# Start-up loads, the first input tile's split, and the input sum of squares of the hybrid decoder step

A Trainium2 kernel in Tile, reviewed for correctness before it was run.

## The reference

~~~python
import jax, jax.numpy as jnp
from jax import lax
import numpy as np
D_MODEL = 1024
BATCH = 1
SEQ = 512
DEPTH = 1
DEC_BATCH = 8
DEC_SEQ = 8
PAST_LEN = 4096
PAGE_SIZE = 128
POOL_WINDOWS = (2, 4, 8, 16)
N_POOL_GROUPS = len(POOL_WINDOWS)
D_POOL = D_MODEL // 2
POOL_GROUP = D_POOL // N_POOL_GROUPS
POOL_BUF = max(POOL_WINDOWS) - 1
D_RNN = D_MODEL
N_RNN_BLOCKS = 8
RNN_BLOCK = D_RNN // N_RNN_BLOCKS
RNN_CONV = 4
RG_C = 8.0
N_HEADS = 4
HEAD_DIM = 128
D_Q = N_HEADS * HEAD_DIM
N_MEM = 256
D_MIX = D_POOL + D_RNN + D_Q
N_BRANCH = 3
D_FF = 3 * D_MODEL
FFN_CONV = 3
EPS = 1e-6
kernel_name = "hybrid_pool_rglru_memxattn_decoder_step"
def rmsnorm(x, g):
    xf = x.astype(jnp.float32)
    y = xf * lax.rsqrt(jnp.mean(xf * xf, axis=-1, keepdims=True) + EPS)
    return (y * g.astype(jnp.float32)).astype(x.dtype)
def causal_dwconv(u, buf, w, b):
    k = w.shape[0]
    t = u.shape[1]
    ext = jnp.concatenate([buf.astype(u.dtype), u], axis=1)
    y = b
    for j in range(k):
        y = y + ext[:, j:j + t] * w[j]
    return y, ext[:, -(k - 1):]
def pool_mixer(u, buf, pos0, w_grp, scale):
    B, T, _ = u.shape
    ext = jnp.concatenate([buf.astype(u.dtype), u], axis=1)
    cs = jnp.cumsum(ext.astype(jnp.float32), axis=1)
    cs = jnp.pad(cs, ((0, 0), (1, 0), (0, 0)))
    pos = pos0 + jnp.arange(T, dtype=jnp.int32)
    outs = []
    for g, w in enumerate(POOL_WINDOWS):
        sl = slice(g * POOL_GROUP, (g + 1) * POOL_GROUP)
        win = cs[:, POOL_BUF + 1:POOL_BUF + 1 + T, sl] - cs[:, POOL_BUF + 1 - w:POOL_BUF + 1 - w + T, sl]
        cnt = jnp.minimum(pos + 1, w).astype(jnp.float32)[None, :, None]
        outs.append(win / cnt)
    d = (jnp.concatenate(outs, axis=-1) - u.astype(jnp.float32)).reshape(B, T, N_POOL_GROUPS, POOL_GROUP)
    y = jnp.einsum('btgc,gcd->btgd', d, w_grp.astype(jnp.float32)).reshape(B, T, D_POOL)
    y = y * scale.astype(jnp.float32)
    return y.astype(u.dtype), ext[:, -POOL_BUF:]
def _lin_combine(c1, c2):
    a1, b1 = c1
    a2, b2 = c2
    return a1 * a2, a2 * b1 + b2
def rglru(u, conv_buf, h0, conv_w, conv_b, w_a, b_a, w_x, b_x, lam):
    xc, new_conv = causal_dwconv(u, conv_buf, conv_w, conv_b)
    B, T, _ = xc.shape
    xf = xc.astype(jnp.float32)
    xb = xf.reshape(B, T, N_RNN_BLOCKS, RNN_BLOCK)
    r = jax.nn.sigmoid(jnp.einsum('btnc,ncd->btnd', xb, w_a.astype(jnp.float32)).reshape(B, T, D_RNN) + b_a.astype(jnp.float32))
    i = jax.nn.sigmoid(jnp.einsum('btnc,ncd->btnd', xb, w_x.astype(jnp.float32)).reshape(B, T, D_RNN) + b_x.astype(jnp.float32))
    log_a = -RG_C * r * jax.nn.softplus(-lam.astype(jnp.float32))
    a = jnp.exp(log_a)
    beta = jnp.sqrt(-jnp.expm1(2.0 * log_a))
    bterm = beta * (i * xf)
    bterm = bterm.at[:, 0].add(a[:, 0] * h0.astype(jnp.float32))
    _, h = lax.associative_scan(_lin_combine, (a, bterm), axis=1)
    return h.astype(u.dtype), new_conv, h[:, -1].astype(h0.dtype)
def mem_kv(mem, g_mem, w_k, w_v):
    B = mem.shape[0]
    mn = rmsnorm(mem, g_mem)
    k = (mn @ w_k).reshape(B, N_MEM, N_HEADS, HEAD_DIM)
    v = (mn @ w_v).reshape(B, N_MEM, N_HEADS, HEAD_DIM)
    return k, v
def cross_attn(q, k, v):
    s = jnp.einsum('bthd,bmhd->bhtm', q.astype(jnp.float32), k.astype(jnp.float32)) * (HEAD_DIM ** -0.5)
    p = jax.nn.softmax(s, axis=-1)
    o = jnp.einsum('bhtm,bmhd->bthd', p, v.astype(jnp.float32))
    return o.astype(q.dtype)
def layer(h, m_k, m_v, pool_buf, rnn_buf, rnn_h0, ffn_buf, pos0, lw):
    B, T, _ = h.shape
    xn = rmsnorm(h, lw['g_mix'])
    z = xn @ lw['w_in']
    u_pool = z[..., :D_POOL]
    u_rnn = z[..., D_POOL:D_POOL + D_RNN]
    q = z[..., D_POOL + D_RNN:].reshape(B, T, N_HEADS, HEAD_DIM)
    gates = jax.nn.sigmoid((xn @ lw['w_gate'] + lw['b_gate']).astype(jnp.float32)).reshape(B, T, N_BRANCH, D_MODEL)
    y_pool, new_pool = pool_mixer(u_pool, pool_buf, pos0, lw['pool_w'], lw['pool_scale'])
    y_rnn, new_rnn_buf, new_h = rglru(u_rnn, rnn_buf, rnn_h0, lw['rnn_conv_w'], lw['rnn_conv_b'],
                                      lw['rnn_wa'], lw['rnn_ba'], lw['rnn_wx'], lw['rnn_bx'], lw['rnn_lambda'])
    y_attn = cross_attn(q, m_k, m_v).reshape(B, T, D_Q)
    merged = (gates[:, :, 0] * (y_pool @ lw['w_br_pool']).astype(jnp.float32)
              + gates[:, :, 1] * (y_rnn @ lw['w_br_rnn']).astype(jnp.float32)
              + gates[:, :, 2] * (y_attn @ lw['w_br_attn']).astype(jnp.float32)).astype(h.dtype)
    h = h + merged @ lw['w_out']
    xn2 = rmsnorm(h, lw['g_ffn'])
    gv = xn2 @ lw['w_up']
    g_pre, val = gv[..., :D_FF], gv[..., D_FF:]
    g_conv, new_ffn = causal_dwconv(g_pre, ffn_buf, lw['ffn_conv_w'], lw['ffn_conv_b'])
    h = h + (jax.nn.gelu(g_conv) * val) @ lw['w_down']
    return h, new_pool, new_rnn_buf, new_h, new_ffn
def setup_inputs(seed: int = 0) -> dict:
    key = jax.random.key(seed)
    ks = iter(jax.random.split(key, 40))
    def nrm(shape, scale):
        return jax.random.normal(next(ks), shape, jnp.float32) * scale
    u = jax.random.uniform(next(ks), (DEPTH, D_RNN), jnp.float32, minval=0.9, maxval=0.999)
    a0 = u ** (1.0 / RG_C)
    rnn_lambda = jnp.log(a0) - jnp.log1p(-a0)
    return {
        'x_prompt': nrm((BATCH, SEQ, D_MODEL), 1.0),
        'x_sample': nrm((DEC_BATCH, DEC_SEQ, D_MODEL), 1.0),
        'mem_prompt': nrm((BATCH, N_MEM, D_MODEL), 1.0),
        'cache_mem_k': nrm((DEPTH, DEC_BATCH, N_MEM, N_HEADS, HEAD_DIM), 1.0),
        'cache_mem_v': nrm((DEPTH, DEC_BATCH, N_MEM, N_HEADS, HEAD_DIM), 1.0),
        'state_pool': nrm((DEPTH, DEC_BATCH, POOL_BUF, D_POOL), 1.0),
        'state_rnn_conv': nrm((DEPTH, DEC_BATCH, RNN_CONV - 1, D_RNN), 1.0),
        'state_rnn_h': nrm((DEPTH, DEC_BATCH, D_RNN), 0.5),
        'state_ffn_conv': nrm((DEPTH, DEC_BATCH, FFN_CONV - 1, D_FF), 1.0),
        'g_mix': 1.0 + nrm((DEPTH, D_MODEL), 0.05),
        'w_in': nrm((DEPTH, D_MODEL, D_MIX), D_MODEL ** -0.5),
        'w_gate': nrm((DEPTH, D_MODEL, N_BRANCH * D_MODEL), D_MODEL ** -0.5),
        'b_gate': nrm((DEPTH, N_BRANCH * D_MODEL), 0.01),
        'pool_w': nrm((DEPTH, N_POOL_GROUPS, POOL_GROUP, POOL_GROUP), POOL_GROUP ** -0.5),
        'pool_scale': 1.0 + nrm((DEPTH, D_POOL), 0.1),
        'rnn_conv_w': nrm((DEPTH, RNN_CONV, D_RNN), RNN_CONV ** -0.5),
        'rnn_conv_b': nrm((DEPTH, D_RNN), 0.01),
        'rnn_wa': nrm((DEPTH, N_RNN_BLOCKS, RNN_BLOCK, RNN_BLOCK), RNN_BLOCK ** -0.5),
        'rnn_ba': nrm((DEPTH, D_RNN), 0.01),
        'rnn_wx': nrm((DEPTH, N_RNN_BLOCKS, RNN_BLOCK, RNN_BLOCK), RNN_BLOCK ** -0.5),
        'rnn_bx': nrm((DEPTH, D_RNN), 0.01),
        'rnn_lambda': rnn_lambda,
        'g_mem': 1.0 + nrm((DEPTH, D_MODEL), 0.05),
        'w_k': nrm((DEPTH, D_MODEL, D_Q), D_MODEL ** -0.5),
        'w_v': nrm((DEPTH, D_MODEL, D_Q), D_MODEL ** -0.5),
        'w_br_pool': nrm((DEPTH, D_POOL, D_MODEL), D_POOL ** -0.5),
        'w_br_rnn': nrm((DEPTH, D_RNN, D_MODEL), D_RNN ** -0.5),
        'w_br_attn': nrm((DEPTH, D_Q, D_MODEL), D_Q ** -0.5),
        'w_out': nrm((DEPTH, D_MODEL, D_MODEL), D_MODEL ** -0.5),
        'g_ffn': 1.0 + nrm((DEPTH, D_MODEL), 0.05),
        'w_up': nrm((DEPTH, D_MODEL, 2 * D_FF), D_MODEL ** -0.5),
        'ffn_conv_w': nrm((DEPTH, FFN_CONV, D_FF), FFN_CONV ** -0.5),
        'ffn_conv_b': nrm((DEPTH, D_FF), 0.01),
        'w_down': nrm((DEPTH, D_FF, D_MODEL), D_FF ** -0.5),
        'g_final': 1.0 + nrm((D_MODEL,), 0.05),
    }
def reference(x_prompt, x_sample, mem_prompt, cache_mem_k, cache_mem_v, state_pool, state_rnn_conv,
              state_rnn_h, state_ffn_conv, g_mix, w_in, w_gate, b_gate, pool_w, pool_scale,
              rnn_conv_w, rnn_conv_b, rnn_wa, rnn_ba, rnn_wx, rnn_bx, rnn_lambda, g_mem, w_k, w_v,
              w_br_pool, w_br_rnn, w_br_attn, w_out, g_ffn, w_up, ffn_conv_w, ffn_conv_b, w_down, g_final):
    Bp = x_prompt.shape[0]
    hp = x_prompt
    hs = x_sample
    p_pool, p_rconv, p_rh, p_fconv, p_mk, p_mv = [], [], [], [], [], []
    s_pool, s_rconv, s_rh, s_fconv = [], [], [], []
    for l in range(DEPTH):
        lw = {
            'g_mix': g_mix[l], 'w_in': w_in[l], 'w_gate': w_gate[l], 'b_gate': b_gate[l],
            'pool_w': pool_w[l], 'pool_scale': pool_scale[l],
            'rnn_conv_w': rnn_conv_w[l], 'rnn_conv_b': rnn_conv_b[l], 'rnn_wa': rnn_wa[l], 'rnn_ba': rnn_ba[l],
            'rnn_wx': rnn_wx[l], 'rnn_bx': rnn_bx[l], 'rnn_lambda': rnn_lambda[l],
            'w_br_pool': w_br_pool[l], 'w_br_rnn': w_br_rnn[l], 'w_br_attn': w_br_attn[l], 'w_out': w_out[l],
            'g_ffn': g_ffn[l], 'w_up': w_up[l], 'ffn_conv_w': ffn_conv_w[l], 'ffn_conv_b': ffn_conv_b[l],
            'w_down': w_down[l],
        }
        mk, mv = mem_kv(mem_prompt, g_mem[l], w_k[l], w_v[l])
        hp, npool, nrc, nrh, nfc = layer(
            hp, mk, mv,
            jnp.zeros((Bp, POOL_BUF, D_POOL), x_prompt.dtype),
            jnp.zeros((Bp, RNN_CONV - 1, D_RNN), x_prompt.dtype),
            jnp.zeros((Bp, D_RNN), state_rnn_h.dtype),
            jnp.zeros((Bp, FFN_CONV - 1, D_FF), x_prompt.dtype),
            0, lw)
        p_pool.append(npool); p_rconv.append(nrc); p_rh.append(nrh); p_fconv.append(nfc)
        p_mk.append(mk); p_mv.append(mv)
        hs, spool, src, srh, sfc = layer(
            hs, cache_mem_k[l], cache_mem_v[l], state_pool[l], state_rnn_conv[l], state_rnn_h[l],
            state_ffn_conv[l], PAST_LEN, lw)
        s_pool.append(spool); s_rconv.append(src); s_rh.append(srh); s_fconv.append(sfc)
    y_prompt = rmsnorm(hp, g_final)
    y_sample = rmsnorm(hs, g_final)
    return (y_prompt, y_sample,
            jnp.stack(p_pool), jnp.stack(p_rconv), jnp.stack(p_rh), jnp.stack(p_fconv),
            jnp.stack(p_mk), jnp.stack(p_mv),
            jnp.stack(s_pool), jnp.stack(s_rconv), jnp.stack(s_rh), jnp.stack(s_fconv))
_drawn_inputs = setup_inputs
def setup_inputs(seed=0):
    import zlib
    import numpy as np
    out = dict(_drawn_inputs(seed))
    spreads = {}
    factors = {'b_gate': 26.537, 'rnn_ba': 22.51, 'rnn_bx': 8.0, 'ffn_conv_b': 8.0}
    for name, (base, spread) in spreads.items():
        noise = np.random.default_rng([zlib.crc32(name.encode()), seed]).standard_normal(out[name].shape)
        drawn = base * np.exp(spread * noise) if base else spread * noise
        out[name] = __import__('jax').numpy.asarray(drawn.astype(out[name].dtype))
    for name, factor in factors.items():
        out[name] = (out[name] * factor).astype(out[name].dtype)
    return out
~~~

## The kernel before

This version passed the check below.

Parts that the change does not touch are left out, as marked.

~~~python
from contextlib import ExitStack
import concourse.bass as bass
import concourse.tile as tile
from concourse import mybir
from concourse._compat import with_exitstack
from concourse.masks import make_identity
F32 = mybir.dt.float32
F32R = mybir.dt.float32r
AF = mybir.ActivationFunctionType
ALU = mybir.AluOpType
AX = mybir.AxisListType
PSUM = bass.MemoryType.PSUM
P = 128
NP_ = 512
NS = 64
T = NP_ + NS
TH = T // 2
KD = 8
NFF = 24
NH = 4
NB = 8
MEM = 256
EPS = 1e-6
UW = 612
RW = 600
PW = 720
PN = 711
NFB = 4
NGR = NFF // NFB
NPRE = 4
OPT = {"pool_add": "DDDD", "gx": "D", "ylo": "P", "ixc": "P", "hp": 100, "ahead": 2, "sq": 3, "madd": "P", "hpw": 100}
NUY, NUG, NUS, NUE = 16, 13, 1, 15
C_GMIX, C_GMEM, C_GFFN, C_GFIN = 0, 8, 16, 24
C_PSC = 32
C_RCW = 36
C_RCB = 68
C_BA, C_BX, C_LAM = 76, 84, 92
C_BG = 100
C_FCW = 124
C_FCB = 196
NPAR = 220
@with_exitstack
def tile_hybrid_decoder_step(ctx: ExitStack, tc: tile.TileContext, A: dict):
    nc = tc.nc
    cst = ctx.enter_context(tc.tile_pool(name="cst", bufs=1))
    sm = ctx.enter_context(tc.tile_pool(name="sm", bufs=2))
    ux = ctx.enter_context(tc.tile_pool(name="ux", bufs=4))
    wp = ctx.enter_context(tc.tile_pool(name="wp", bufs=3))
    mix = ExitStack()
    ua = mix.enter_context(tc.tile_pool(name="ua", bufs=1))
    ue = mix.enter_context(tc.tile_pool(name="ue", bufs=NUE))
    mc = mix.enter_context(tc.tile_pool(name="mc", bufs=1))
    psp = mix.enter_context(tc.tile_pool(name="psp", bufs=3, space=PSUM))
    right = {"side": "right", "reuse_waits": "tile"}
    phase = ExitStack()
    pp = phase.enter_context(tc.tile_pool(name="pp", bufs=2, **right))
    FF = {}
    uid, cur = [0], [""]
    def nm(p):
        uid[0] += 1
        return f"{p}{uid[0]}{cur[0]}"
    def unit_of(tag, bufs):
        def al(w=T, dt=F32):
            return ua.tile([P, T], dt, tag=tag, name=nm(tag), bufs=bufs)[:, :w]
        return al
    ty, tg, ts_ = unit_of("y", NUY), unit_of("g", NUG), unit_of("s", NUS)
    def xu(tag, shape, dt=F32R):
        return ux.tile([P] + shape, dt, tag=tag, name=nm(tag))
    def te(w=UW, dt=F32):
        if FF:
            return FF["v"].tile([P, T], dt, tag="v", name=nm("v"))[:, :w]
        return ue.tile([P, UW], dt, tag="e", name=nm("e"))[:, :w]
    def ps():
        return psp.tile([P, 2, 512], F32, tag="ps", name=nm("ps"))
    def eng(c):
        return nc.gpsimd if c == "P" else nc.vector
    def pq():
        if FF:
            return FF["d"].tile([P, 2, 512], F32, tag="d", name=nm("pd"))[:, 0, :]
        return psp.tile([P, 512], F32, tag="pq", name=nm("pq"), bufs=2)
    def f(ap):
        return ap.bitcast(F32)
    def v2(t):
        return t.rearrange("p (a b) -> p a b", a=2)
    def w2(ap):
        return ap if len(ap.shape) == 2 else ap.rearrange("p a b -> p (a b)")
    def sview(t, c0, sw, nb=NB):
        return t[:, c0 : c0 + nb * sw].rearrange("p (b c) -> p b c", b=nb)
    def split_to(hi, lo, src):
        nc.scalar.activation(hi, src, AF.Copy)
        nc.vector.tensor_tensor(lo, src, f(hi), ALU.subtract)
    def split(src, w=T, al=None):
        al = al or ty
        hi, lo = al(w, F32R), al(w, F32R)
        split_to(hi, lo, src)
        return hi, lo
    sched = make_schedule()
    seq = [k for op in sched for k in op_weights(op)]
    def weight_ap(k):
        n, i = k
        return w2(A[n][i])
    class Weights:
        ahead, dma_ahead = 2, 2
        def __init__(self):
            self.raw, self.hl, self.nr, self.ns, self.i = {}, {}, 0, 0, 0
        def load_to(self, i):
            while self.nr <= min(i, len(seq) - 1):
                ap = weight_ap(seq[self.nr])
                w = ap.shape[1]
                t = wp.tile([P, 1024], F32, tag="raw", name=nm("wr"), bufs=2)
                for c in self.parts(self.nr, w):
                    nc.sync.dma_start(t[:, c], ap[:, c])
                self.raw[self.nr] = t[:, :w]
                self.nr += 1
        @staticmethod
        def parts(i, w):
            return tuple(slice(c, c + 256) for c in range(0, 1024, 256)) if i == 0 else (slice(0, w),)
        def first(self):
            t = wp.tile([P, 1024], F32, tag="raw", name=nm("wr"), bufs=2)
            hi = wp.tile([P, 1024], F32R, tag="hi", name=nm("wh"))
            lo = wp.tile([P, 1024], F32R, tag="lo", name=nm("wl"))
            ap = weight_ap(seq[0])
            self.nr = self.ns = 1
            self.hl[0] = (hi, lo)
            for c in self.parts(0, 1024):
                nc.sync.dma_start(t[:, c], ap[:, c])
                split_to(hi[:, c], lo[:, c], t[:, c])
                yield
        def split_to(self, i):
            while self.ns <= min(i, len(seq) - 1):
                self.load_to(self.ns)
                r = self.raw.pop(self.ns)
                w = r.shape[1]
                hi = wp.tile([P, 1024], F32R, tag="hi", name=nm("wh"))[:, :w]
                lo = wp.tile([P, 1024], F32R, tag="lo", name=nm("wl"))[:, :w]
                for c in self.parts(self.ns, w):
                    split_to(hi[:, c], lo[:, c], r[:, c])
                self.hl[self.ns] = (hi, lo)
                self.ns += 1
        def get(self, key):
            i = self.i
            assert seq[i] == key, (seq[i], key)
            self.i += 1
            self.split_to(i)
            out = self.hl.pop(i)
            self.load_to(i + self.dma_ahead)
            if i < 2:
                self.split_to(i + 1)
            elif key[0] == "w_out":
                self.split_to(i + OPT["ahead"])
            else:
                with tc.high_priority(offset=OPT["hp"]):
                    self.split_to(i + OPT["ahead"])
            return out
    W = Weights()
    H288 = (slice(0, 288), slice(288, 576))
    HPS = (slice(0, 256), slice(256, 576))
    def mm3(out, w, xs, halves, first=True, last=True):
        wh, wl = w
        K = len(xs)
        for k in range(K):
            xh, xl = xs[k]
            ks = slice(k * P, (k + 1) * P)
            for i, (a, b) in enumerate(((wh, xh), (wh, xl), (wl, xh))):
                for c, hs in enumerate(halves):
                    nc.tensor.matmul(
                        out[:, c, : hs.stop - hs.start],
                        a[:, ks],
                        b[:, hs],
                        start=(first and k == 0 and i == 0),
                        stop=(last and k == K - 1 and i == 2),
                    )
    def wmm(key, xs, halves):
        w = W.get(key)
        p_ = ps()
        mm3(p_, w, xs, halves)
        return p_
    par = cst.tile([P, NPAR], F32, name="par")
    st_pool = mc.tile([P, 4, NB, 15], F32, name="st_pool")
    st_rnn = mc.tile([P, NB, NB, 3], F32, name="st_rnn")
    st_h = mc.tile([P, NB, NB], F32, name="st_h")
    st_ffn = cst.tile([P, NFF, NB, 2], F32, name="st_ffn")
    so_pool = mc.tile([P, 4, 9, 15], F32, name="so_pool")
    so_rnn = mc.tile([P, NB, 9, 3], F32, name="so_rnn")
    so_h = mc.tile([P, NB, 9], F32, name="so_h")
    so_ffn = cst.tile([P, NFF, 9, 2], F32, name="so_ffn")
    ident = cst.tile([P, P], F32, name="ident")
    ones = cst.tile([P, 1], F32, name="ones")
    dmy = cst.tile([P, 1], F32, name="dmy")
    lam = cst.tile([P, 8], F32, name="lam")
    icnt = cst.tile([P, 16], F32, name="icnt")
    def pc(c):
        return par[:, c : c + 1]
    def rstd_cols(sq, ntok):
        nt = (ntok + P - 1) // P
        p_ = pq()
        r = sm.tile([P, 8], F32, tag="rs", name=nm("rs"))
        v = sm.tile([P, 8], F32, tag="rv", name=nm("rv"))
        s = sm.tile([P, 8], F32, tag="rt", name=nm("rt"))
        nc.gpsimd.memset(v, 1.0)
        for t in range(nt):
            n = min(P, ntok - t * P)
            for i, q_ in enumerate(sq):
                nc.tensor.matmul(
                    p_[:n, t : t + 1], q_[:, t * P : t * P + n], ones, start=(i == 0), stop=(i == len(sq) - 1)
                )
        fl = ntok // P
        nc.vector.tensor_scalar(v[:, :fl], p_[:, :fl], 1.0 / 1024.0, EPS, ALU.mult, ALU.add)
        if nt > fl:
            n = ntok - fl * P
            nc.vector.tensor_scalar(v[:n, fl:nt], p_[:n, fl:nt], 1.0 / 1024.0, EPS, ALU.mult, ALU.add)
        nc.scalar.activation(s, v, AF.Sqrt)
        nc.vector.reciprocal(r, s)
        nc.vector.tensor_tensor(s, r, r, ALU.mult)
        nc.vector.scalar_tensor_tensor(s, s, -0.5, v, ALU.mult, ALU.mult)
        nc.vector.scalar_tensor_tensor(r, s, 1.5, r, ALU.add, ALU.mult)
        return r
    def rstd_bcast(r, ntok, al=None):
        nt = (ntok + P - 1) // P
        out = (al or ts_)(ntok)
        for g in range(0, nt, 4):
            p_ = pq()
            w = min(512, ntok - g * P)
            for t in range(g, min(g + 4, nt)):
                n = min(P, ntok - t * P)
                c = (t - g) * P
                nc.tensor.matmul(
                    p_[:, c : c + n], r[:n, t : t + 1].to_broadcast([n, P]), ident[:n, :n], start=True, stop=True
                )
            nc.scalar.activation(out[:, g * P : g * P + w], p_[:, :w], AF.Copy)
        return out
    class SqSum:
        def __init__(self, w):
            self.acc, self.w = None, w
        def add(self, x, eng=None):
            s = te(self.w)
            nc.scalar.activation(s, x, AF.Square)
            if self.acc is not None:
                (eng or nc.gpsimd).tensor_tensor(s, self.acc, s, ALU.add)
            self.acc = s
    def scaled_split_to(hi, lo, x, gcol):
        nc.scalar.activation(hi, x, AF.Identity, scale=pc(gcol))
        nc.vector.scalar_tensor_tensor(lo, x, pc(gcol), f(hi), ALU.mult, ALU.subtract)
    def scaled_evac(ext, p_, rbt, off, sw, so):
        nc.vector.tensor_tensor(
            v2(ext[:, off : off + NP_]), p_[:, :, :256], v2(rbt[:, :NP_]), ALU.mult
        )
        nc.vector.tensor_tensor(
            sview(ext, off + NP_, sw)[:, :, so:sw], sview(p_[:, 1], 256, 8), sview(rbt, NP_, 8), ALU.mult
        )
    S = {}
    def op_start():
        nc.sync.dma_start(par, A["par"])
        nc.gpsimd.memset(ones, 1.0)
        nc.scalar.activation(dmy, ones, AF.Sqrt)
        make_identity(nc, ident)
        xg, xs = [], []
        wf = W.first()
        for k in range(KD):
            next(wf, None)
            x = te(T)
            nc.sync.dma_start(x, A["xT"][:, k, :])
            xs.append(x)
            xt = xu(("xa", "xb")[k % 2], [2, T])
            hi, lo = xt[:, 0], xt[:, 1]
            scaled_split_to(hi, lo, x, C_GMIX + k)
            xg.append((hi, lo))
            if k == 4:
                W.load_to(1)
        for c in range(16):
            nc.gpsimd.memset(icnt[:, c : c + 1], 1.0 / (c + 1))
        S["xg"], S["xs"] = xg, xs
    def op_states():
        nc.sync.dma_start(st_rnn, A["st_rnn"])
        nc.sync.dma_start(st_pool, A["st_pool"])
    def op_rstd_x():
        nc.sync.dma_start(lam, A["par"][:, C_LAM : C_LAM + 8])
        nc.sync.dma_start(st_h, A["st_h"])
        nc.sync.dma_start(st_ffn, A["st_ffn"])
        sq = SqSum(T)
        for k in range(OPT["sq"], KD):
            sq.add(S["xs"][k], nc.vector)
        pa = None
        for k in range(OPT["sq"]):
            s = te(T)
            nc.gpsimd.tensor_tensor(s, S["xs"][k], S["xs"][k], ALU.mult)
            if pa is not None:
                nc.gpsimd.tensor_tensor(s, pa, s, ALU.add)
            pa = s
        nc.vector.tensor_tensor(sq.acc, sq.acc, pa, ALU.add)
        S["rb"] = rstd_bcast(rstd_cols((sq.acc,), T), T)
    sp8 = cst.tile([P, 8], F32, name="sp8")
    nsp8 = cst.tile([P, 8], F32, name="nsp8")
    def op_lambda():
        nlam, alam, ey, den, s2, pol = (sm.tile([P, 8], F32, tag=f"l{i}", name=f"lam{i}", bufs=1) for i in range(6))
        nc.vector.tensor_scalar(nlam, lam, -1.0, None, ALU.mult)
        nc.vector.tensor_tensor(alam, lam, nlam, ALU.max)
        nc.scalar.activation(ey, alam, AF.Exp, scale=-1.0)
        nc.vector.tensor_scalar(den, ey, 2.0, None, ALU.add)
        nc.vector.reciprocal(den, den)
        nc.vector.tensor_tensor(ey, ey, den, ALU.mult)
        nc.vector.tensor_tensor(s2, ey, ey, ALU.mult)
        nc.vector.memset(pol, 1.0 / 19.0)
        for d in (17, 15, 13, 11, 9, 7, 5, 3, 1):
            nc.vector.tensor_tensor(pol, pol, s2, ALU.mult)
            nc.vector.tensor_scalar(pol, pol, 1.0 / d, None, ALU.add)
        nc.vector.tensor_tensor(pol, pol, ey, ALU.mult)
        nc.vector.tensor_scalar(nlam, nlam, 0.0, None, ALU.max)
        nc.vector.scalar_tensor_tensor(pol, pol, 2.0, nlam, ALU.mult, ALU.add)
        nc.vector.tensor_scalar(sp8, pol, 8.0, None, ALU.mult)
        nc.vector.tensor_scalar(nsp8, pol, -8.0, None, ALU.mult)
    RH = (slice(0, 300), slice(300, 600))
    y_rnn = [None] * 8
    y_pool = [None] * 4
    wab = {}
    def load_wab(n):
        if n > 7:
            return
        r = pp.tile([P, 256], F32, tag="rab", name=nm("rab"), bufs=3)
        nc.sync.dma_start(r, A["wab"][n])
        with tc.high_priority(offset=OPT["hpw"]):
            hi = pp.tile([P, 256], F32R, tag="hab", name=nm("hab"), bufs=3)
            lo = pp.tile([P, 256], F32R, tag="lab", name=nm("lab"), bufs=3)
            split_to(hi, lo, r)
        wab[n] = (hi, lo)
    def op_pool_w():
        praw = te(512)
        nc.sync.dma_start(praw, w2(A["pool_w"]))
        S["pw"] = split(praw, 512, te)
    def op_rnn_mm(n):
        ext = te()
        nc.gpsimd.memset(ext[:, 0:3], 0.0)
        nc.gpsimd.tensor_copy(sview(ext, 515, 11)[:, :, 0:3], st_rnn[:, n])
        S["rp", n] = ext, wmm(("w_in", 4 + n), S["xg"], HPS)
    def op_rnn_conv(n):
        ext, p_ = S.pop(("rp", n))
        load_wab(n)
        scaled_evac(ext, p_, S["rb"], 3, 11, 3)
        nc.gpsimd.tensor_copy(so_rnn[:, n], sview(ext, 512, 11, 9)[:, :, 0:3])
        xc = te(RW)
        cw = C_RCW + 4 * n
        nc.vector.tensor_scalar(xc, ext[:, 0:RW], pc(cw), pc(C_RCB + n), ALU.mult, ALU.add)
        for j in range(1, 4):
            nc.vector.scalar_tensor_tensor(xc, ext[:, j : j + RW], pc(cw + j), xc, ALU.mult, ALU.add)
        S["xc", n] = xc
        S["xch", n] = split(xc, RW, te)
    def op_rnn_gate(n):
        xc, xs = S.pop(("xc", n)), [S.pop(("xch", n))]
        hi, lo = wab.pop(n)
        out = []
        for e, bc in enumerate((C_BA, C_BX)):
            es = slice(e * P, (e + 1) * P)
            t = te(RW)
            for hs in RH:
                p_ = pq()
                mm3(p_.unsqueeze(1), (hi[:, es], lo[:, es]), xs, (hs,))
                nc.scalar.activation(t[:, hs], p_[:, :300], AF.Sigmoid, bias=pc(bc + n))
            out.append(t)
        r, i = out
        eng(OPT["ixc"]).tensor_tensor(i, i, xc, ALU.mult)
        S["r", n], S["gx", n] = r, i
    def op_rnn_a(n):
        r = S.pop(("r", n))
        a, th = te(), te()
        nc.scalar.activation(a[:, :RW], r, AF.Exp, scale=nsp8[:, n : n + 1])
        nc.scalar.activation(th[:, :RW], r, AF.Tanh, scale=sp8[:, n : n + 1])
        nc.scalar.activation(r, a[:, :RW], AF.Square)
        nc.vector.scalar_tensor_tensor(th[:, :RW], r, 1.0, th[:, :RW], ALU.add, ALU.mult)
        S["a", n] = a, th
    def op_rnn_b(n):
        a, th = S.pop(("a", n))
        gx = S.pop(("gx", n))
        nc.scalar.activation(th[:, :RW], th[:, :RW], AF.Sqrt)
        eng(OPT["gx"]).tensor_tensor(gx, gx, th[:, :RW], ALU.mult)
        nc.gpsimd.memset(sview(a, 512, 11)[:, :, 2], 0.0)
        nc.gpsimd.tensor_copy(sview(gx, 512, 11)[:, :, 2], st_h[:, n])
        hs = th
        nc.vector.tensor_tensor_scan(hs[:, :RW], a[:, :RW], gx, 0.0, ALU.mult, ALU.add)
        nc.gpsimd.tensor_copy(so_h[:, n], sview(hs, 511, 11, 9)[:, :, 0])
        hi, lo = ty(T, F32R), ty(T, F32R)
        for o, i in ((lambda t: t[:, :NP_], hs[:, :NP_]), (lambda t: sview(t, NP_, 8), sview(hs, 512, 11)[:, :, 3:11])):
            nc.scalar.activation(o(hi), i, AF.Copy)
            eng(OPT["ylo"]).tensor_tensor(o(lo), i, f(o(hi)), ALU.subtract)
        y_rnn[n] = (hi, lo)
    def op_pool_mm(g):
        ext = pp.tile([P, PW], F32, tag="pe", name=nm("pext"), bufs=2)
        nc.gpsimd.memset(ext[:, 0:15], 0.0)
        nc.gpsimd.tensor_copy(sview(ext, 527, 23)[:, :, 0:15], st_pool[:, g])
        S["pp", g] = ext, wmm(("w_in", g), S["xg"], HPS)
    def op_pool_win(g):
        ext, p_ = S.pop(("pp", g))
        scaled_evac(ext, p_, S["rb"], 15, 23, 15)
        nc.gpsimd.tensor_copy(so_pool[:, g], sview(ext, 512, 23, 9)[:, :, 0:15])
        cur, sh, c0 = ext, 1, 0
        for _ in range(g + 1):
            nxt = pp.tile([P, PW], F32, tag="pw", name=nm("pw"), bufs=3)
            c0 += sh
            eng(OPT["pool_add"][g]).tensor_tensor(nxt[:, c0:PN], cur[:, c0:PN], cur[:, c0 - sh : PN - sh], ALU.add)
            cur, sh = nxt, sh * 2
        S["pc", g] = cur, ext
    def op_pool_d(g):
        cur, ext = S.pop(("pc", g))
        wnd = 2 << g
        d = pp.tile([P, PW], F32, tag="pw", name=nm("pd"), bufs=3)[:, :T]
        nc.vector.scalar_tensor_tensor(
            d[:, :NP_], cur[:, 15 : 15 + NP_], 1.0 / wnd, ext[:, 15 : 15 + NP_], ALU.mult, ALU.subtract
        )
        nc.vector.scalar_tensor_tensor(
            sview(d, NP_, 8), sview(cur, 527, 23)[:, :, 15:23], 1.0 / wnd,
            sview(ext, 527, 23)[:, :, 15:23], ALU.mult, ALU.subtract,
        )
        tmp = sm.tile([P, 16], F32, tag="pt", name=nm("pt"))
        nc.vector.tensor_tensor(tmp[:, : wnd - 1], cur[:, 15 : 15 + wnd - 1], icnt[:, : wnd - 1], ALU.mult)
        nc.vector.tensor_tensor(d[:, : wnd - 1], tmp[:, : wnd - 1], ext[:, 15 : 15 + wnd - 1], ALU.subtract)
        S["pd", g] = split(d, T, te)
    def op_pool_out(g):
        pwh, pwl = S["pw"]
        gs = slice(g * P, (g + 1) * P)
        hi, lo = ty(T, F32R), ty(T, F32R)
        xs = [S.pop(("pd", g))]
        for hs in H288:
            p2 = pq()
            mm3(p2.unsqueeze(1), (pwh[:, gs], pwl[:, gs]), xs, (hs,))
            scaled_split_to(hi[:, hs], lo[:, hs], p2[:, :TH], C_PSC + g)
        y_pool[g] = (hi, lo)
    merged = [None] * 8
    y_attn = []
    gates = {}
    def op_gate(b, m):
        p_ = wmm(("w_gate", 8 * b + m), S["xg"], H288)
        g = (tg if b < 2 else te if m < 4 else ty)(T)
        nc.vector.tensor_tensor(v2(g), p_[:, :, :TH], v2(S["rb"]), ALU.mult)
        nc.scalar.activation(g, g, AF.Sigmoid, bias=pc(C_BG + 8 * b + m))
        gates[b, m] = g
        if (b, m) == (2, 7):
            nc.scalar.activation(dmy, g[:, :1], AF.Sqrt)
    def op_branch(b, m):
        nm_, ys = (("br_pool", y_pool), ("br_rnn", y_rnn), ("br_attn", y_attn))[b]
        g = gates.pop((b, m))
        p_ = wmm((nm_, m), ys, H288)
        nc.vector.tensor_tensor(v2(g), p_[:, :, :TH], v2(g), ALU.mult)
        if b == 0:
            merged[m] = g
        else:
            eng("D" if b == 2 and m in (4, 6, 7) else OPT["madd"]).tensor_tensor(merged[m], merged[m], g, ALU.add)
    def op_mem():
        memg = []
        sqm = SqSum(512)
        for k2 in range(4):
            x = te(512)
            nc.sync.dma_start(x, w2(A["memT"][:, 2 * k2 : 2 * k2 + 2, :]))
            hi, lo = te(512, F32R), te(512, F32R)
            for e in range(2):
                s = slice(e * MEM, (e + 1) * MEM)
                scaled_split_to(hi[:, s], lo[:, s], x[:, s], C_GMEM + 2 * k2 + e)
                memg.append((hi[:, s], lo[:, s]))
            sqm.add(x)
        S["memg"] = memg
        S["sqm"] = sqm
    def op_rstd_m():
        sqm = S.pop("sqm")
        sq = te(MEM)
        nc.gpsimd.tensor_tensor(sq, sqm.acc[:, :MEM], sqm.acc[:, MEM:512], ALU.add)
        S["rm"] = rstd_cols((sq,), MEM)
        S["rmb"] = rstd_bcast(S["rm"], MEM, te)
    kT, vT = [None] * 2, [None] * 2
    def op_k_mm(hp):
        p_ = pq()
        for e in range(2):
            w = W.get(("w_k", 2 * hp + e))
            mm3(p_[:, e * MEM : (e + 1) * MEM].unsqueeze(1), w, S["memg"], (slice(0, MEM),))
        S["kp", hp] = p_
    def op_k(hp):
        p_ = S.pop(("kp", hp))
        ko = te(512)
        nc.vector.tensor_tensor(v2(ko), v2(p_), S["rmb"].unsqueeze(1).to_broadcast([P, 2, MEM]), ALU.mult)
        nc.gpsimd.dma_start(w2(A["o_k"][:, 2 * hp : 2 * hp + 2, :]), ko)
        kT[hp] = split(ko, 512)
    def op_v():
        vps = ps()
        for c in range(4):
            wh, wl = W.get(("w_v", c))
            for k2 in range(2):
                k = 2 * c + k2
                mh, ml = S["memg"][k]
                for mt in range(2):
                    ms = slice(mt * P, (mt + 1) * P)
                    ws = slice(k2 * 512, (k2 + 1) * 512)
                    for i, (a, b) in enumerate(((mh, wh), (mh, wl), (ml, wh))):
                        nc.tensor.matmul(
                            vps[:, mt, :], a[:, ms], b[:, ws], start=(k == 0 and i == 0), stop=(k == 7 and i == 2)
                        )
        for mt in range(2):
            vo = te(512)
            nc.vector.tensor_scalar(vo, vps[:, mt, :], S["rm"][:, mt : mt + 1], None, ALU.mult)
            nc.gpsimd.dma_start(A["o_v"][:, mt, :], vo)
            vT[mt] = split(vo, 512)
    SC = 128.0 ** -0.5
    def softmax(src, np_):
        mx = sm.tile([P, 2], F32, tag="mx", name=nm("mx"), bufs=4)
        ssum = sm.tile([P, 2], F32, tag="ssum", name=nm("ss"), bufs=4)
# ... lines 502 to 510 left out
        for h in range(2):
            hs = slice(h * MEM, (h + 1) * MEM)
            nc.vector.tensor_scalar(pt[:np_, hs], pt[:np_, hs], ssum[:np_, h : h + 1], None, ALU.mult)
        return pt
    qs = [None] * 4
    qmask = [None] * 2
    def op_open_attn():
        phase.close()
        S["at"] = phase.enter_context(tc.tile_pool(name="at", bufs=2, **right))
# ... lines 520 to 522 left out
    def op_q(h):
        p_ = wmm(("w_in", 12 + h), S["xg"], HPS)
        qt = te(T)
        rb = S["rb"]
        nc.vector.tensor_tensor(v2(qt[:, :NP_]), p_[:, :, :256], v2(rb[:, :NP_]), ALU.mult)
        nc.vector.tensor_tensor(qt[:, NP_:], p_[:, 1, 256:320], rb[:, NP_:], ALU.mult)
        for g in range(2):
            nc.gpsimd.tensor_copy(sview(qmask[g], h * P, 40, 4)[:, :, 0:8], sview(qt, NP_ + 32 * g, 8, 4))
# ... lines 531 to 541 left out
    def op_ptrans(hp, i):
        pt = S.pop(("pt", hp, i))
        half, s = i // 2, i % 2
        if s == 0:
            S["pth", hp, half] = [
                tuple(S["at"].tile([P, 512], F32R, tag="pth", name=nm("pth"), bufs=4) for _ in range(2)) for _ in range(2)
# ... lines 548 to 556 left out
    def op_pv(hp, half):
        if half == 0:
            al = ty if hp else tg
            for _ in range(2):
                y_attn.append((al(T, F32R), al(T, F32R)))
        op = ps()
        pt = S.pop(("pth", hp, half))
        hs = slice(half * 256, (half + 1) * 256)
        for e in range(2):
            hd = slice((2 * hp + e) * P, (2 * hp + e + 1) * P)
# ... lines 567 to 575 left out
            oh, ol = y_attn[2 * hp + e]
            split_to(oh[:, hs], ol[:, hs], op[:, e, :256])
    def kv_load(nm_, b):
        t = S["at"].tile([P, 1024], F32, tag="kv", name=nm(nm_), bufs=4)
        nc.sync.dma_start(t, w2(A[nm_][b]))
        return t
    def op_sscore():
# ... lines 583 to 594 left out
    def op_strans():
# ... lines 596 to 598 left out
        for c in range(4):
            t = te()
            nc.gpsimd.memset(t, 0.0)
            pm.append(t)
        for c in range(4):
            nc.tensor.transpose(tp[:, c * P : (c + 1) * P], pt[:, c * P : (c + 1) * P], ident)
        for c in range(4):
            for e in range(NH):
                dst = sview(pm[c], e * P, 40, 4)[:, :, 0:8]
                src = sview(tp, c * P + e * 32, 8, 4)
                if e % 2:
                    nc.scalar.activation(dst, src, AF.Copy)
                else:
                    nc.vector.tensor_copy(dst, src)
        S["pm"] = pm
# ... lines 614 to 644 left out
    def op_load_h(m):
        if m == 0:
            phase.close()
            S["fp"] = phase.enter_context(tc.tile_pool(name="fp", bufs=1, **right))
            S["h"] = S["fp"].tile([P, KD, T], F32, tag="h", name="h")
        h[m] = S["h"][:, m, :]
        nc.sync.dma_start(h[m], A["xT"][:, m, :])
    mgh = {}
    def op_msplit(m):
# ... lines 654 to 658 left out
    def op_ffn():
        mix.close()
        ff = ExitStack()
        def pool(name, bufs, space=None):
            kw = {} if space is None else {"space": space}
            return ff.enter_context(tc.tile_pool(name=name, bufs=bufs, reuse_waits="tile", **kw))
        fb, fr, fs, fu = pool("fb", 1), pool("fr", 2), pool("fs", 3), pool("fu", 6)
# ... lines 666 to 668 left out
        hr = hrs.enter_context(tc.tile_pool(name="hr", bufs=1, reuse_waits="tile"))
        FF.update(v=fv, d=pd)
        S["h3"] = S["h"]
        def bank():
            return pb.tile([P, 512], F32, tag="b", name=nm("pb"))
        def tu():
            return fu.tile([P, TH], F32, tag="u", name=nm("u"))
        def bt(i, w=1152):
            return fb.tile([P, 1152], F32R, tag=f"b{i}", name=nm(f"b{i}_"))[:, :w]
        def raw():
            return wp.tile([P, 1024], F32, tag="raw", name=nm("wr"), bufs=2)
        def ring():
            return (
                wp.tile([P, 1024], F32R, tag="hi", name=nm("wh")),
                wp.tile([P, 1024], F32R, tag="lo", name=nm("wl")),
            )
        def single():
            return (
                fs.tile([P, 512], F32R, tag="sh", name=nm("sh")),
                fs.tile([P, 512], F32R, tag="sl", name=nm("sl")),
# ... lines 689 to 692 left out
        def wo_load(m):
            r = raw()
            nc.sync.dma_start(r, weight_ap(("w_out", m)))
            wo[m] = bt(2 * m - 6, 1024), bt(2 * m - 5, 1024)
            split_to(*wo[m], r)
        hw = [[None, None], [None, None]]
        sqs = {}
        def out_mm(c, m, ks_=range(8), p_=None):
            p_ = bank() if p_ is None else p_
            wh, wl = wo[m]
            for k in ks_:
# ... lines 704 to 710 left out
        def out_post(c, m, p_):
            hs = h[m][:, H288[c]]
            nc.vector.tensor_tensor(hs, p_[:, :TH], hs, ALU.add)
            s = tu()
            nc.scalar.activation(s, hs, AF.Square)
            if m == 0:
                sqs[c] = [s]
            elif m < 7:
                nc.gpsimd.tensor_tensor(s, sqs[c][0], s, ALU.add)
                sqs[c] = [s]
            else:
                sqs[c].append(s)
            nc.scalar.activation(hw[c][m // 4][:, m % 4, :], hs, AF.Identity, scale=pc(C_GFFN + m))
        def bcast(r):
            p_ = pq()
# ... lines 726 to 734 left out
        B = {}
# ... lines 736 to 741 left out
        def load_R(j):
            R[j] = fr.tile([P, 1536], F32, tag="R", name=nm("R"))
            nc.sync.dma_start(R[j][:, 512:], w2(wu[j][:, 2:4]))
            nc.sync.dma_start(R[j][:, :512], wu[j][:, 0])
        def load_S(j):
            SR[j] = raw() if j > 2 else xu("xb" if j else "xa", [1152], F32)[:, :1024]
            nc.sync.dma_start(SR[j], w2(wu[j][:, 0:2]))
            nc.gpsimd.dma_start(SR[j], w2(wu[j][:, 1:3]), accum_op=ALU.add)
        def load_D(g, q):
            DR[g, q] = raw()
            nc.sync.dma_start(DR[g, q], A["w_down"][g, q])
        def load_A(j):
            R["A", j] = raw()
            nc.sync.dma_start(R["A", j], w2(wu[j][:, 2:4]))
        def prep_A(j):
            WA[j] = ring()
            r = R.pop(("A", j)) if ("A", j) in R else R[j][:, 512:]
            split_to(*WA[j], r)
        def prep_S2(j):
# ... lines 761 to 789 left out
        C = {}
# ... lines 791 to 810 left out
        def P5(j):
# ... lines 812 to 814 left out
            C["x", j] = ext = FF["x"].tile([P, UW], F32, tag="x", name=nm("ext"))
# ... lines 816 to 827 left out
        def conv(j):
            ext = C["x", j]
            nc.gpsimd.tensor_copy(so_ffn[:, j], sview(ext, 512, 10, 9)[:, :, 0:2])
            gc = FF["x"].tile([P, UW], F32, tag="x", name=nm("gc"))
# ... lines 832 to 850 left out
        def down(g, m):
            wh, wl = WD[g, m // 2]
            p_ = pd.tile([P, 2, 512], F32, tag="d", name=nm("pd"))
            for k in range(NFB):
                xh, xl = prods[g * NFB + k]
                ks = slice((m % 2) * 512 + k * P, (m % 2) * 512 + (k + 1) * P)
                for i, (a, b) in enumerate(((wh, xh), (wh, xl), (wl, xh))):
                    for c, hs in enumerate(H288):
                        nc.tensor.matmul(
                            p_[:, c, :TH], a[:, ks], b[:, hs],
                            start=(k == 0 and i == 0), stop=(k == NFB - 1 and i == 2),
                        )
            nc.vector.tensor_tensor(v2(h[m]), p_[:, :, :TH], v2(h[m]), ALU.add)
        wo[0], wo[1], wo[2] = (W.get(("w_out", m)) for m in range(3))
        hw[0] = [hr.tile([P, 4, TH], F32, tag=f"r{i}", name=nm("hr")) for i in range(2)]
        for m in range(8):
            if m + 3 < 8:
                wo_load(m + 3)
            if m == 0:
                first2 = [out_mm(0, i, range(7)) for i in range(2)]
            out_post(0, m, out_mm(0, m, (7,), first2[m]) if m < 2 else out_mm(0, m))
        hw[1] = [xu("xa", [4, TH], F32) for i in range(2)]
        xt2 = xu("xa", [4, TH], F32)
        load_S(0)
        for m in range(8):
            out_post(1, m, out_mm(1, m))
            if m == 0:
                r1 = rstd_cols(sqs[0], TH)
                load_R(0)
            if m == 2:
# ... lines 881 to 900 left out
        load_S(2)
        r2 = rstd_cols(sqs[1], TH)
        P1(1)
        prep_A(3)
# ... lines 905 to 987 left out
        for q in range(4):
            r = raw()
            nc.sync.dma_start(r, A["w_down"][last, q])
            WD[last, q] = bt(2 * q, 1024), bt(2 * q + 1, 1024)
            split_to(*WD[last, q], r)
        FC = (slice(0, 320), slice(320, 576))
        def last_mm(c, m):
# ... lines 995 to 1010 left out
            if m < 7:
                S["sqf", c].add(hc)
            else:
                s7 = te(n)
                nc.scalar.activation(s7, hc, AF.Square)
                S["sq7", c] = s7
            nc.scalar.activation(hc, hc, AF.Identity, scale=pc(C_GFIN + m))
        def fin_cols(c):
            cs = FC[c]
            S["fr", c] = rstd_cols((S["sqf", c].acc, S["sq7", c]), cs.stop - cs.start)
        def final(c):
            cs = FC[c]
# ... lines 1023 to 1031 left out
            for q_ in range(4):
                ms = slice(2 * q_, 2 * q_ + 2)
                hc = S["h"][:, ms, cs]
                nc.vector.tensor_tensor(hc, hc, rl[:, :n].unsqueeze(1).to_broadcast([P, 2, n]), ALU.mult)
                (nc.sync, nc.scalar)[q_ % 2].dma_start(A["yT"][:, ms, cs], hc)
        for m in range(8):
            last_mm(0, m)
# ... lines 1039 to 1048 left out
    L = locals()
# ... lines 1050 to 1072 left out
OPS = {
# ... lines 1074 to 1080 left out
MIX = """
# ... lines 1082 to 1090 left out
_OUTS = {
# ... lines 1092 to 1099 left out
def kernel(**inputs):
# ... lines 1101 to 1105 left out
    I = {k: np.asarray(v) for k, v in inputs.items()}
    C = np.ascontiguousarray
# ... lines 1108 to 1117 left out
    arr = {
        "xT": C(xall.reshape(T, KD, P).transpose(2, 1, 0)),
        "memT": C(I["mem_prompt"].reshape(MEM, KD, P).transpose(2, 1, 0)),
        "w_in": mtiles(I["w_in"][0]),
# ... lines 1122 to 1132 left out
    }
    par = [
        feat(I["g_mix"][0]), feat(I["g_mem"][0]), feat(I["g_ffn"][0]), feat(I["g_final"]),
        feat(I["pool_scale"][0]),
# ... lines 1137 to 1141 left out
    ]
    arr["par"] = C(np.concatenate(par, axis=1))
    arr["st_pool"] = C(feat(I["state_pool"][0]).transpose(0, 3, 1, 2))
    arr["st_rnn"] = C(feat(I["state_rnn_conv"][0]).transpose(0, 3, 1, 2))
# ... lines 1146 to 1151 left out
    for k, a in arr.items():
        aps[k] = nc.dram_tensor(f"in_{k}", a.shape, _mybir.dt.from_np(a.dtype), kind="ExternalInput").ap()
    for k, s in _OUTS.items():
        aps[k] = nc.dram_tensor(k, s, F32, kind="ExternalOutput").ap()
# ... lines 1156 to 1176 left out
~~~

## The change

The change shortens the path to the first matmul. The parameter table is loaded from the ScalarE queue, so the sync queue can start on the input at once. The first input tile arrives and is split in two column pieces, with the first weight chunk between them. The squares of the first three input tiles move from GpSimd to ScalarE and VectorE. The two partial sums are now joined by accumulation in the ones-matmul instead of a vector add, and the small lambda load moves to the op that consumes it.

~~~diff
--- before.py
+++ after.py
@@ -249,22 +249,29 @@
             sview(ext, off + NP_, sw)[:, :, so:sw], sview(p_[:, 1], 256, 8), sview(rbt, NP_, 8), ALU.mult
         )
     S = {}
     def op_start():
-        nc.sync.dma_start(par, A["par"])
+        nc.scalar.dma_start(par, A["par"])
         nc.gpsimd.memset(ones, 1.0)
         nc.scalar.activation(dmy, ones, AF.Sqrt)
         make_identity(nc, ident)
         xg, xs = [], []
         wf = W.first()
         for k in range(KD):
-            next(wf, None)
             x = te(T)
-            nc.sync.dma_start(x, A["xT"][:, k, :])
-            xs.append(x)
             xt = xu(("xa", "xb")[k % 2], [2, T])
             hi, lo = xt[:, 0], xt[:, 1]
-            scaled_split_to(hi, lo, x, C_GMIX + k)
+            if k == 0:
+                nc.sync.dma_start(x[:, HPS[0]], A["xT"][:, 0, HPS[0]])
+                next(wf)
+                nc.sync.dma_start(x[:, HPS[1]], A["xT"][:, 0, HPS[1]])
+                for hs in HPS:
+                    scaled_split_to(hi[:, hs], lo[:, hs], x[:, hs], C_GMIX)
+            else:
+                next(wf, None)
+                nc.sync.dma_start(x, A["xT"][:, k, :])
+                scaled_split_to(hi, lo, x, C_GMIX + k)
+            xs.append(x)
             xg.append((hi, lo))
             if k == 4:
                 W.load_to(1)
         for c in range(16):
@@ -273,27 +280,26 @@
     def op_states():
         nc.sync.dma_start(st_rnn, A["st_rnn"])
         nc.sync.dma_start(st_pool, A["st_pool"])
     def op_rstd_x():
-        nc.sync.dma_start(lam, A["par"][:, C_LAM : C_LAM + 8])
         nc.sync.dma_start(st_h, A["st_h"])
         nc.sync.dma_start(st_ffn, A["st_ffn"])
         sq = SqSum(T)
         for k in range(OPT["sq"], KD):
             sq.add(S["xs"][k], nc.vector)
         pa = None
         for k in range(OPT["sq"]):
             s = te(T)
-            nc.gpsimd.tensor_tensor(s, S["xs"][k], S["xs"][k], ALU.mult)
+            nc.scalar.activation(s, S["xs"][k], AF.Square)
             if pa is not None:
-                nc.gpsimd.tensor_tensor(s, pa, s, ALU.add)
+                nc.vector.tensor_tensor(s, pa, s, ALU.add)
             pa = s
-        nc.vector.tensor_tensor(sq.acc, sq.acc, pa, ALU.add)
-        S["rb"] = rstd_bcast(rstd_cols((sq.acc,), T), T)
+        S["rb"] = rstd_bcast(rstd_cols((pa, sq.acc), T), T)
     sp8 = cst.tile([P, 8], F32, name="sp8")
     nsp8 = cst.tile([P, 8], F32, name="nsp8")
     def op_lambda():
         nlam, alam, ey, den, s2, pol = (sm.tile([P, 8], F32, tag=f"l{i}", name=f"lam{i}", bufs=1) for i in range(6))
+        nc.sync.dma_start(lam, A["par"][:, C_LAM : C_LAM + 8])
         nc.vector.tensor_scalar(nlam, lam, -1.0, None, ALU.mult)
         nc.vector.tensor_tensor(alam, lam, nlam, ALU.max)
         nc.scalar.activation(ey, alam, AF.Exp, scale=-1.0)
         nc.vector.tensor_scalar(den, ey, 2.0, None, ALU.add)
~~~

## The check

The check is the build for the chip, then a run in the instruction-level simulator with its race detector on. The run must end, and the outputs must be finite and agree with the reference within bounds. The ways it can end:

A. it passes
B. a data race: two accesses to the same memory (SBUF, PSUM or DRAM) that nothing orders, a PSUM bank conflict among them
C. a semaphore race: a wait that different increments can meet, or an increment or clear that is not ordered with a wait and can change what the wait sees
D. deadlock or hang: instructions wait on each other for ever, whether the build finds the cycle, the simulator stops, or the run times out
E. NaN or inf turns up in an output or on the way
F. wrong values: finite, but they differ from the reference by more than the check allows
G. a read of memory that was never written or still holds another tile's data, or an access out of bounds
H. the build refuses the kernel: no space, an operand or instruction that the hardware rules do not allow, or a check of the builder such as low-precision accumulation
I. the chip stops the program with an error

## The review, before the run

**Accumulation in `rstd_cols((pa, sq.acc), T)`.** This place deserves the least trust. Formerly each column of `p_` was a single matmul with start and stop both set. Now each of the five columns (four of 128 tokens, one of 64) is a two-matmul group in one PSUM bank.

A `start` matmul clears the written-bits of the whole 2 KiB bank on its quadrants; the Trainium skill's PSUM page says so. If all `pa` matmuls ran before the `sq.acc` ones, the start of column 1 would clear column 0's bits. The second half of column 0 would then overwrite instead of add. `pa` may well be ready before `sq.acc`, so order matters.

The loop issues `for t` outside and `for i, q_` inside, so each column's group closes before the next opens. Tile keeps same-bank accesses within one PSUM tile in order. The same function already runs with two tiles in `rstd_cols(sqs[0], TH)` and in `fin_cols`, where the second tile also becomes ready late. Those calls are in the version that passed.

**Slots of tag `e` (15).** The peak in `op_rstd_x` does not grow. Before the change, `sq.acc` and the last `pa` were already alive together, for the closing add. Now both live until the matmuls. No `te` is allocated between, because `rstd_cols` takes `pq` and `sm` tiles and `rstd_bcast` takes `ts_`. The allocations are still five for `sq` and three for `pa`, in the same order. If program order fits the slots, moving work between engines creates no cycle.

**First tile in two pieces.** `HPS` is 0:256 and 256:576, which covers all 576 columns of `x`, `hi` and `lo` with no overlap or gap. Each `scaled_split_to` reads only columns that its DMA wrote, and Tile tracks both writes. `C_GMIX` equals `C_GMIX + k` at k = 0. Later readers of the full `x` wait for both DMAs. `W.first` already fills a tile in pieces this way.

**Generator `wf`.** It yields four times. `next(wf)` at k = 0 takes chunk 0; k = 1, 2, 3 take the rest; k = 4 exhausts it, with default `None`. So the first weight is fully loaded and split before `W.load_to(1)`, as before. `raw` has two slots, used for weights 0 and 1.

**`xt` allocated earlier.** Only the `tile()` call moves. Tags `xa` and `xb` have four slots each, for eight tiles. `xs` and `xg` are still appended once per k, in order.

**`par` on the ACT queue.** `par` has one writer, `nc.scalar.dma_start(par, A["par"])`. Readers through `pc(...)` get a wait on that DMA from Tile. The ScalarE queue already issues output DMAs in `final`. A semaphore shared between SP and ACT transfers is Tile's to order, and the kernel already mixes both queues.

**`lam`.** Its load now sits in `op_lambda`, ahead of its visible readers `nlam` and `alam`. The other `op_rstd_x` loads go to `st_h` and `st_ffn`. Both `A["par"]` transfers only read DRAM.

**`pa` chain.** ScalarE writes `s` with Square, then VectorE adds the older `pa` in place. These are cross-engine dependencies on tracked tiles. All operands are fp32 in SBUF starting at partition 0, so no quadrant mismatch arises.

**Numerics.** The sum still covers tiles 0–2 in `pa` and 3–7 in `sq.acc`, each exactly once. Only the fp32 rounding order differs. Scaling by 1/1024, EPS and the Newton step are unchanged. ScalarE Square already served tiles 3–7.

**Uninitialised reads.** `v` is still memset to 1.0, and the partial fifth column reads only 64 partitions of `p_`. Both accumulated tiles are written over all T columns.

Chances: A 0.94, B 0.01, C 0.01, D 0.01, E 0.003, F 0.015, G 0.004, H 0.005, I 0.003.

Forecast: A.

## The result

The version passed the check. It also gave the right result on a Trainium2 chip.

## Which parts matter

Each of these was run through the same check:

- the change without its part at lines 253 to 253 (from `nc.sync.dma_start(par, A["par"])`) of the kernel before: passed the check
- the change without its part at lines 260 to 266 (from `next(wf, None)`) of the kernel before: passed the check
- the change without its part at lines 277 to 277 (from `nc.sync.dma_start(lam, A["par"][:, C_LAM : C_LAM + 8])`) of the kernel before: passed the check

## Why

**The two-tile sum of squares.** `rstd_cols((pa, sq.acc), T)` now adds two tiles in PSUM. With T = 576, `nt` is 5: four columns of 128 tokens and one of 64, all in the one bank that `pq()` gives. The loop is `for t in range(nt)` outside and `for i, q_ in enumerate(sq)` inside, with `start=(i == 0), stop=(i == len(sq) - 1)`. Each column's pair of matmuls therefore finishes before the next column's start.

A start matmul clears the written-bits of the bank on its quadrants but leaves the data, as the Trainium skill's PSUM page states. Finished columns keep their sums because no later matmul writes them.

Swapping the two loops would break it (not run):
- All five `pa` starts would come first, each clearing the bits of earlier columns.
- The second pass would overwrite columns 0, 1 and 2 entirely, and column 3 on partitions 0 to 63.
- Only partitions 64 to 127 of column 3 and the 64 tokens of column 4 would still add.
- The other tokens would hold the squares of five input tiles out of eight, and on the chip the result would be finite and wrong.

The same function already took two tiles through `rstd_cols(sqs[0], TH)` and `fin_cols` in the version that passed.

**The count of squares.** `range(OPT["sq"], KD)` gives k = 3 to 7 and `range(OPT["sq"])` gives 0 to 2, so each of the eight tiles enters once. The deleted vector add that joined `pa` and `sq.acc` is replaced by the second matmul. Deleting it while still passing only `(sq.acc,)` would have lost three tiles (not run).

**Slots of tag `e`.** The op still takes five `te` tiles for `sq` and three for `pa`, in the same code order. `sq.acc` and the last `pa` already lived together until the old add. They now live until the matmuls, and no `te` lies between: `rstd_cols` uses `pq` and `sm`, and `rstd_bcast` falls back to `ts_`. A `te` tile allocated there could have to find one of the 15 slots while both are still held.

**The first input tile.** `HPS` is 0:256 and 256:576, so the two loads cover all 576 columns once. Each `scaled_split_to` reads only columns that one load wrote, and the tile tracking orders the pair. A gap would have left unwritten columns for the matmuls (not run).

`next(wf)` is called once per trip, so the four chunks of the first weight go out at k = 0 to 3. The call at k = 4 ends the generator and takes the default. `xs.append(x)` stays outside the branch, so tile 0 is not dropped from `S["xs"]`. The run that left out the change at lines 260 to 266 also passed.

**The parameter table.** `nc.scalar.dma_start(par, A["par"])` stands in code before the first ScalarE work that reads `par`, the Identity inside `scaled_split_to`. In code order the holder is the transfer and the waiter is the later activation, so this wait makes no cycle on that queue. The run with the load back on sync passed.

**The lambda load.** The transfer into `lam` now stands directly above `nlam`, its first visible reader. Removing the old line without adding the new one would have left `lam`, which `nlam` reads, with no write at all (not run). The run that kept the old line as well passed.

**What is not settled.** No run left out the part that moves the squares or the part that changes the matmul sum, so these rest on the whole version's pass. The runs do not show whether the start became faster.

## On a chip

The chip can begin with written-bits and PSUM data left by an earlier kernel; the Trainium skill's PSUM page describes this. Here `start=(i == 0)` on each column's first matmul clears the bits, and the chip run gave the right result.

## The review in hindsight

The forecast was right. The deciding step was the reading of the loop order: "The loop issues `for t` outside and `for i, q_` inside, so each column's group closes before the next opens." It was backed by two callers that already passed two tiles.

The slot step also held, because it compared how long `sq.acc` and `pa` lived before and after and then looked for a `te` allocation in between. Its closing sentence, "If program order fits the slots, moving work between engines creates no cycle", is worded too broadly. What supports it here is that the allocations and their code order are unchanged; the engines that fill the `pa` tiles and the point where the last `pa` is released do move.

The `par` paragraph leaned on the tracking of waits. It could have added that the transfer stands ahead of the waiting activation in ScalarE's own code order.

## What to carry to other kernels

When a vector add is replaced by accumulation in a matmul, check that each column's group closes before the next start in the same bank, since a start clears the written-bits of the whole bank on its quadrants. Then count that every operand still enters the sum once, and compare how long the operand tiles now hold their slots. When a load is split or moved, check that the pieces cover the tile and that the load stands ahead of its first reader in code.
